# Hybrid convolution, gated-recurrence and attention block with routed expert layers

A Trainium2 kernel in Tile, and a series of changes to it. Each change is traced through the code, then its result is given.

The head streams modulation weights through `head_get`, computes the RMS scale of the sixteen `xs` tiles, and splits each modulated tile into F32R parts `xh` and `xl` for three-matmul products. The input ticks run 4-tile weight slabs through TensorE, while `beside_in` issues convolution taps, modulation sums, recurrence and attention generator steps, and context work between them. The output ticks multiply the split `mix` tiles by `w_out`; after twelve of them `open_out` closes `work` and opens the pools for routing and experts. SBUF tiles share tagged slots such as `t2` (27), `raw` (6) and `kx` (4), and PSUM has four `mm` and four `bg` banks. Tile derives every semaphore from tile accesses, so reads, writes and slot reuse are ordered by the code's data flow.

## The inputs

The reference program's inputs, by name, type and shape:

~~~text
x: float32 [1, 512, 2048]
c: float32 [1, 2048]
ctx: float32 [1, 256, 2048]
c_ctx: float32 [2048]
w_ada: float32 [1, 2048, 12288]
b_ada: float32 [1, 12288]
g_mix: float32 [1, 2048]
g_ffn: float32 [1, 2048]
w_in: float32 [1, 2048, 6656]
conv_w: float32 [1, 31, 512]
conv_b: float32 [1, 512]
conv_ln_g: float32 [1, 512]
conv_ln_b: float32 [1, 512]
na_rpb: float32 [1, 16, 15, 31]
hgrn_lb: float32 [1, 2, 512]
hgrn_norm_g: float32 [1, 512]
w_out: float32 [1, 2048, 2048]
w_router_group: float32 [1, 2048, 4]
b_router_group: float32 [1, 4]
w_router_expert: float32 [1, 2048, 32]
b_router_expert: float32 [1, 32]
w_exp_gate: float32 [1, 32, 2048, 512]
w_exp_up: float32 [1, 32, 2048, 512]
w_exp_down: float32 [1, 32, 512, 2048]
g_final: float32 [2048]
~~~

## The kernel

This version passes the check below. Parts that the changes do not touch are left out, as marked.

~~~python
from collections import deque
from contextlib import ExitStack
import concourse.bass as bass
import concourse.tile as tile
from concourse import mybir
from concourse._compat import with_exitstack
F32 = mybir.dt.float32
F32R = mybir.dt.float32r
BF16 = mybir.dt.bfloat16
U8 = mybir.dt.uint8
AF = mybir.ActivationFunctionType
ALU = mybir.AluOpType
AX = mybir.AxisListType
PSUM = bass.MemoryType.PSUM
P = 128
D = 2048
KT = D // P
T = 512
L = 256
S = T + L
ROWS = 8
CK = 31
HC = 4
NHEAD = 16
NE = 32
NL = 4 + NE
CAP = 64
EPS = 1e-6
RUN = 265
NSTART = 6
LEAD = 2
SUMS = (3, 6, 9)
BUDGET, ATTN, MOST = 0.7, 1.0, 3
NW = 6
SPLITS = {0: (4,), 1: (5,), 2: (6, 7), 4: (8,), 5: (9,), 6: (10, 11), 8: (12,), 9: (13,), 10: (14,), 11: (15,)}
STEPS = (0, 3, 3, 2, 2, 1, 1, 1, 1, 1, 1, 0, 0)
FIRST = (6, 4, 4, 2)
BOTH = ("k", "v", "zf", "zb", "i")
HEAD = ("zf", "zb", "i", "hq", "g")
MIX_ORDER = [0, 1, 2, 3, 12, 13, 14, 15, 4, 5, 6, 7, 8, 9, 10, 11]
@with_exitstack
def hybrid_block_kernel(ctx: ExitStack, tc: tile.TileContext, I, out):
# ... lines 43 to 45 left out
    const = ctx.enter_context(tc.tile_pool(name="const", bufs=1))
    psum = ctx.enter_context(tc.tile_pool(name="psum", bufs=4, space=PSUM))
    def mmbank(name):
        return psum.tile([P, 512], F32, name=name, tag="mm")
    def bank(name):
        return psum.tile([P, 512], F32, name=name, tag="bg")
    s_work, s_x = (ctx.enter_context(ExitStack()) for _ in range(2))
    slab = ctx.enter_context(tc.tile_pool(name="slab", bufs=1))
    work = s_work.enter_context(tc.tile_pool(name="work", bufs=1))
    xpool = s_x.enter_context(tc.tile_pool(name="xpool", bufs=1, side="right"))
    vec = work.tile([P, I["vec"].shape[1]], F32, name="vec")
    nc.sync.dma_start(vec, I["vec"])
    cf = const.tile([P, 256], F32, name="cf")
    nc.sync.dma_start(cf, I["cf"])
    onesc = work.tile([P, P], F32, name="onesc")
    nc.gpsimd.memset(onesc, 1.0 / 512)
    ident = cf[:, 0:128]
    ones = cf[:, 128:256]
    c_in = vec[:, 0:32].rearrange("p (k t) -> p k t", t=2)
    b_ada = vec[:, 32:128]
    g_mix = vec[:, 128:144]
    g_ffn = vec[:, 144:160]
# ... lines 68 to 71 left out
    conv_w = vec[:, 176:300].rearrange("p (c k) -> p c k", k=CK)
    sel = vec[:, 300:302]
    strips = vec[:, 302:306]
    sc = work.tile([P, KT, 2], F32, name="sc")
    nc.scalar.activation(sc, c_in, AF.Silu)
    mods = const.tile([P, 6, KT, 2], F32, name="mods")
    warm = const.tile([P, 1], F32, name="warm")
    def table(f):
        nc.scalar.activation(warm, ones[:, 0:1], f)
    table(AF.Ln)
    def rsqrt_newton(dst, v, r):
        nc.vector.scalar_tensor_tensor(v, v, -0.5, r, op0=ALU.mult, op1=ALU.mult)
        nc.vector.tensor_mul(v, v, r)
        nc.vector.scalar_tensor_tensor(dst, v, 1.5, r, op0=ALU.add, op1=ALU.mult)
    def t2(name, dtype=F32, shape=None):
        return work.tile(shape or [P, 512], dtype, name=name, tag="t2", bufs=27)
    def t1(name, dtype=F32, shape=None):
        return work.tile(shape or [P, 256], dtype, name=name, tag="t1", bufs=7)
    def raw(name, shape=None):
        return slab.tile(shape or [P, 512], F32, name=name, tag="raw", bufs=6)
    def small(name, w=1):
        return work.tile([P, w], F32, name=name, tag=f"s{w}", bufs=8)
    def split_tiles(n):
        return [slab.tile([P, n], F32R, name=name, tag=name, bufs=2) for name in ("wh", "wl")]
    def split(w, n=512, scale=None):
        wh, wl = split_tiles(n)
        if scale:
            nc.scalar.mul(wh, w, scale)
            nc.vector.scalar_tensor_tensor(wl, w, scale, wh.bitcast(F32), op0=ALU.mult, op1=ALU.subtract)
        else:
            nc.scalar.copy(wh, w)
            nc.vector.tensor_sub(wl, w, wh.bitcast(F32))
        return wh, wl
    cs = work.tile([P, KT, 32], F32, name="cs", tag="bias", bufs=2)
    nc.gpsimd.memset(cs, 0.0)
    nc.vector.tensor_copy(cs[:, :, 0:2], sc)
    xs = []
    acc0 = t2("ss_acc")
    for k in range(KT):
        x_t = t2(f"x{k}")
        nc.sync.dma_start(x_t, I["xT"][k])
        xs.append(x_t)
    seq = deque()
    for k in range(KT):
        for q in range(8):
            seq.append(("ada", k, q))
            if q == 3 and k:
                seq.append(("st", k - 1, 1))
            if q == 7:
                seq.append(("st", k, 0))
    seq.append(("st", KT - 1, 1))
    here = {}
    def head_load():
        n, k, q = seq.popleft()
        if n == "st":
            w = raw("w_st")
            nc.sync.dma_start(w[:, 0:384], I["w_st"][k, q])
        else:
            if q in (1, 5):
                w = raw("w_ada")
            elif q in (0, 2, 4):
                w = work.tile([P, 512], F32, name="w_ada", tag="kx", bufs=4)
            else:
                w = t2("w_ada")
            nc.sync.dma_start(w, I["w_ada1"][k, :, 2 * q:2 * q + 2])
        here[n, k, q] = w
    def head_get(*key):
        while seq and (len(here) < 12 or key not in here):
            head_load()
        return here.pop(key)
    for k in range(KT):
        if k == 0:
            nc.scalar.activation(acc0, xs[k], AF.Square)
        else:
            sq = t2("sq")
            nc.scalar.activation(sq, xs[k], AF.Square)
            nc.vector.tensor_add(acc0, acc0, sq)
    xh = xpool.tile([P, KT, S], F32R, name="xh")
    xl = xpool.tile([P, KT, S], F32R, name="xl")
    def head_mm(k, q, acc):
        w = head_get("ada", k, q)
        for i in range(2):
            kt = 2 * q + i
            g = kt % 4
            nc.tensor.matmul(acc[32 * g:32 * g + 32, 0:256], cs[:, kt, :], w[:, 256 * i:256 * i + 256],
                             start=kt < 4, stop=kt >= KT - 4, tile_position=(0, 32 * g))
    def head_mods(k, a_s):
        pm = bank("pm")
        nc.tensor.matmul(pm[:, 0:2], a_s[:, 0:128], sel, start=True, stop=True)
        nc.tensor.matmul(pm[:, 2:4], a_s[:, 128:256], sel, start=True, stop=True)
        t = small("m2", 2)
        nc.vector.tensor_scalar(t, pm[:, 0:2], b_ada[:, 16 + k:17 + k], 1.0, op0=ALU.add, op1=ALU.add)
        nc.vector.tensor_scalar(mods[:, 1, k, :], pm[:, 2:4], b_ada[:, k:k + 1], None, op0=ALU.add)
        nc.vector.tensor_scalar(mods[:, 0, k, :], t, g_mix[:, k:k + 1], None, op0=ALU.mult)
    def modulated(k):
        x_t, a, b = xs[k], mods[:, 0, k, 0:1], mods[:, 1, k, 0:1]
        nc.scalar.activation(xh[:, k, 0:T], x_t, AF.Identity, bias=b, scale=a)
        nc.vector.tensor_scalar(x_t, x_t, a, b, op0=ALU.mult, op1=ALU.add)
        nc.vector.tensor_sub(xl[:, k, 0:T], x_t, xh[:, k, 0:T].bitcast(F32))
    def product(po, h, l, mh_, ml_, first, last):
        nc.tensor.matmul(po, h, mh_, start=first, stop=False)
        nc.tensor.matmul(po, h, ml_, start=False, stop=False)
        nc.tensor.matmul(po, l, mh_, start=False, stop=last)
    ps0 = {}
    prods, wst = deque(), {}
    def start_product(k, u):
        if k == 0:
            ps0[u] = (mmbank if u < 4 else bank)(f"p_start{u}")
        wh, wl = wst[k, u // 3]
        sl = slice(128 * (u % 3), 128 * (u % 3) + 128)
        product(ps0[u], wh[:, sl], wl[:, sl], xh[:, k, 0:T], xl[:, k, 0:T], k == 0, k == KT - 1)
    def run(q, n):
        for _ in range(min(n, len(q))):
            q.popleft()()
    ss = bank("ss")
    nc.tensor.matmul(ss, ones, acc0, start=True, stop=True)
    v0, rstd = t2("v0"), acc0
    nc.vector.tensor_scalar(v0, ss, 1.0 / D, EPS, op0=ALU.mult, op1=ALU.add)
    r0 = t2("r0")
    nc.scalar.activation(r0, v0, AF.Ln)
    nc.scalar.activation(r0, r0, AF.Exp, scale=-0.5)
    rsqrt_newton(rstd, v0, r0)
    a_s = None
    for k in range(KT + 2):
        if k < KT:
            acc = bank("acc")
        for q in range(8):
            if k < KT:
                head_mm(k, q, acc)
            if 1 <= k <= KT and q in (0, 4):
                wst[k - 1, q // 4] = split(head_get("st", k - 1, q // 4)[:, 0:384], 384)
            if q == 1 and 1 <= k <= KT:
                head_mods(k - 1, a_s)
                modulated(k - 1)
            run(prods, 1)
            if 1 <= k <= KT and q in (3, 7):
                half = q // 4
                prods += [lambda u=u, k=k: start_product(k - 1, u) for u in range(3 * half, 3 * half + 3)]
        if k < KT:
            a_s = t1("a_s")
            nc.scalar.copy(a_s, acc[:, 0:256])
        if k < KT:
            nc.vector.tensor_mul(xs[k], xs[k], rstd)
    run(prods, len(prods))
    def context():
        acc = None
        for j, x_t in enumerate(xcs):
            sq = t2("sq", shape=[P, 2, L])
            nc.scalar.activation(sq, x_t, AF.Square)
            if j:
                nc.gpsimd.tensor_tensor(acc, acc, sq, op=ALU.add)
            else:
                acc = sq
            if j % 4 == 3:
                yield 0.1
        yield 0.1
        yield 0.0
        ssc = bank("ssc")
        for j in range(2):
            nc.tensor.matmul(ssc[:, 0:L], ones, acc[:, j], start=j == 0, stop=j == 1)
        v, r = t1("v1"), t1("r1")
        nc.vector.tensor_scalar(v, ssc[:, 0:L], 1.0 / D, EPS, op0=ALU.mult, op1=ALU.add)
        yield 0.3
        nc.scalar.activation(r, v, AF.Ln)
        nc.scalar.activation(r, r, AF.Exp, scale=-0.5)
        yield 0.1
        rsqrt_newton(r, v, r)
        yield 1.0
        rows = r[:, None, :].to_broadcast([P, 2, L])
        for j in range(LEAD + 8):
            if j < 8:
                nc.gpsimd.tensor_tensor(xcs[j], xcs[j], rows, op=ALU.mult)
            j -= LEAD
            if j < 0:
                continue
            for i in range(2):
                k, x_t = 2 * j + i, xcs[j][:, i]
                nc.scalar.activation(x_t, x_t, AF.Identity, bias=mods[:, 1, k, 1:2], scale=mods[:, 0, k, 1:2])
            h, l = (t[:, 2 * j:2 * j + 2, T:S] for t in (xh, xl))
            nc.scalar.copy(h, xcs[j])
            nc.gpsimd.tensor_tensor(l, xcs[j], h.bitcast(F32), op=ALU.subtract)
            yield 0.0
    cmask = work.tile([P, 3, 256], BF16, name="cmask")
    lmask = work.tile([P, 8, P], U8, name="lmask")
    for v in range(3):
        m = t1("cm")
        nc.sync.dma_start(m, I["cmask"][:, v])
        nc.gpsimd.tensor_copy(cmask[:, v], m)
    for v in range(0, 8, 4):
        m = t2("lm", shape=[P, 4, P])
        nc.sync.dma_start(m, I["lmask"][:, v:v + 4])
        nc.gpsimd.tensor_copy(lmask[:, v:v + 4], m)
    mix = {}
    taps = deque()
    stages = deque()
    mod_ops = deque()
    def step(n=1):
        cost, rest = 0.0, []
        for _ in range(n):
            while stages:
                try:
                    y = next(stages[0])
                    cost += y if isinstance(y, float) else 0.2
                    if callable(y):
                        cost += 0.8
                        rest.append(y)
                    break
                except StopIteration:
                    stages.popleft()
        return cost, rest
    def rest_of_mods():
        loads = deque()
        def load(j, kt):
            w = raw("w_ada2")
            nc.sync.dma_start(w, I["w_ada2"][j, :, kt])
            loads.append(w)
        seq = [(j, kt) for j in range(16) for kt in range(KT)]
        ahead = iter(seq)
        accs = {}
        def one(j, kt):
            nxt = next(ahead, None)
            if nxt:
                load(*nxt)
            if kt == 0:
                accs[j] = t2("m_acc")
                nc.vector.tensor_scalar(accs[j], loads.popleft(), sc[:, kt, 0:1], None, op0=ALU.mult)
            else:
                nc.vector.scalar_tensor_tensor(accs[j], loads.popleft(), sc[:, kt, 0:1], accs[j],
                                               op0=ALU.mult, op1=ALU.add)
        def total(j):
            a = accs.pop(j)
            sums = bank("sums")
            for i in range(4):
                nc.tensor.matmul(sums[32 * i:32 * i + 32, 0:128], ones[:, 0:32], a[:, cc(i)], start=True, stop=True,
                                 tile_position=(0, 32 * i))
            rows = t1("rows", shape=[P, 128])
            nc.scalar.copy(rows, sums[:, 0:128])
            yield
            pm = bank("pm")
            nc.tensor.matmul(pm[:, 0:4], rows, strips, start=True, stop=True)
            yield
            which, k0 = j // 4, 4 * (j % 4)
            m = mods[:, 2 + which, k0:k0 + 4, 0]
            nc.vector.tensor_tensor(m, pm[:, 0:4], b_ada[:, 32 + 16 * which + k0:36 + 16 * which + k0], op=ALU.add)
            if which == 2:
                nc.vector.tensor_scalar(m, m, 1.0, None, op0=ALU.add)
                nc.vector.tensor_mul(m, m, g_ffn[:, k0:k0 + 4])
        def first():
            load(*next(ahead))
            load(*next(ahead))
        mod_ops.append(first)
        sums = None
        for j, kt in seq:
            mod_ops.append(lambda j=j, kt=kt: one(j, kt))
            if j and kt in SUMS:
                mod_ops.append(sums)
            if kt == KT - 1:
                sums = lambda g=total(j): next(g, None)
        mod_ops.extend([sums] * 3)
    def conv_in(j, pa_, pg):
        hp = t2("hp")
        nc.scalar.activation(hp, pg, AF.Sigmoid)
        nc.vector.tensor_mul(hp, pa_, hp)
        mix[j] = t2(f"mix{j}")
        def tap(k):
            d = k - CK // 2
            if d == 0:
                nc.vector.tensor_scalar(mix[j], hp, conv_w[:, j, k:k + 1], conv_b[:, j:j + 1], op0=ALU.mult, op1=ALU.add)
                return
            o, i = slice(max(0, -d), T - max(0, d)), slice(max(0, d), T - max(0, -d))
            nc.vector.scalar_tensor_tensor(mix[j][:, o], hp[:, i], conv_w[:, j, k:k + 1], mix[j][:, o],
                                           op0=ALU.mult, op1=ALU.add)
        for k in [CK // 2] + [k for k in range(CK) if k != CK // 2]:
            taps.append(lambda k=k: tap(k))
    def conv_norm(calm):
        tot = t2("ctot")
        for j in range(3):
            nc.gpsimd.tensor_tensor(tot, mix[j + 1], tot if j else mix[0], op=ALU.add)
        yield
        yield
        mu = bank("mu")
        nc.tensor.matmul(mu, onesc, tot, start=True, stop=True)
        yield
        sqs = []
        for j in range(4):
            nc.vector.tensor_tensor(mix[j], mix[j], mu, op=ALU.subtract)
            sqs.append(t2("csq"))
            nc.scalar.activation(sqs[j], mix[j], AF.Square)
            yield
        for j in range(3):
            nc.gpsimd.tensor_tensor(sqs[0], sqs[0], sqs[j + 1], op=ALU.add)
        yield
        yield
        var = bank("var")
        nc.tensor.matmul(var, onesc, sqs[0], start=True, stop=True)
        yield
        v, r = t2("rs_v"), t2("rs_r")
        nc.vector.tensor_scalar(v, var, 1.0, EPS, op0=ALU.mult, op1=ALU.add)
        nc.scalar.activation(r, v, AF.Ln)
        yield
        nc.scalar.activation(r, r, AF.Exp, scale=-0.5)
# ... lines 373 to 375 left out
        for j in range(4):
            nc.gpsimd.tensor_tensor(mix[j], mix[j], r, op=ALU.mult)
            yield
        while not calm():
            yield
        for j in range(4):
            nc.scalar.activation(mix[j], mix[j], AF.Silu, bias=ln_b[:, j:j + 1], scale=ln_g[:, j:j + 1])
    def chunks(t):
        return t.rearrange("p (c t) -> p c t", t=P)
    def cc(c):
        return slice(128 * c, 128 * c + 128)
    def gate_of(pz, pzc):
        f, fc, k, kc = t2("f"), t1("fc"), t2("k"), t1("kc")
        nc.scalar.activation(f, pz, AF.Sigmoid)
        nc.scalar.activation(k, pz, AF.Sigmoid, scale=-1.0)
        nc.scalar.activation(fc, pzc[:, 0:L], AF.Sigmoid)
        nc.scalar.activation(kc, pzc[:, 0:L], AF.Sigmoid, scale=-1.0)
        return f, fc, k, kc
    def context_key(d, fc, kc):
        w = t1("wc")
        a, b = (w[:, L - 2::-1], fc[:, L - 1:0:-1]) if d == 0 else (w[:, 1:L], fc[:, 0:L - 1])
        e = L - 1 if d == 0 else 0
        nc.gpsimd.memset(w[:, e:e + 1], 1.0)
        nc.vector.tensor_tensor_scan(a, b, b, 1.0, op0=ALU.mult, op1=ALU.min)
        nc.vector.tensor_mul(w, w, kc)
        return w
    def gate_in(d, pz, pzc):
        f, fc, k, kc = gate_of(pz, pzc)
        return f, k, context_key(d, fc, kc)
    def copy_in(ps):
        v, vc = t2("iv"), t1("ivc")
        nc.scalar.copy(v, ps[0])
        nc.scalar.copy(vc, ps[1][:, 0:L])
        return v, vc
    def silu_in(pz, name):
        r = t2(name)
        nc.scalar.activation(r, pz, AF.Silu)
        return r
    def hgrn(h, z, vals, q, g):
# ... lines 415 to 419 left out
        A = t2("A")
        X, lv = {}, {}
        def end(d, m):
            return m - 1 if d == 0 else 0
# ... lines 424 to 439 left out
            def rest():
                for d in range(2):
                    n, f, e = near[d], 1 - near[d], end(d, m)
                    nc.vector.tensor_mul(v4(pp[d])[:, :, n], v4(pp[d])[:, :, n],
                                         v4(pp[d])[:, :, f, e:e + 1].to_broadcast(shp))
            return rest
        def products(b, keys, queries, other=0):
            for c in range(4):
                for j in range(2):
                    s_, t_ = 128 * c + 64 * j, 128 * c + 64 * (j ^ other)
                    nc.tensor.matmul(b[64 * j:64 * j + 64, t_:t_ + 64], keys[:, s_:s_ + 64], queries[:, t_:t_ + 64],
                                     start=True, stop=True, tile_position=(0, 64 * j))
        def quarter(t, j, i):
            return t[64 * j:64 * j + 64, :, 64 * i:64 * i + 64]
        def take(b, l):
            for j in range(2):
                if l == 6:
                    nc.scalar.copy(quarter(chunks(A), j, 1 - j), quarter(chunks(b), j, 1 - j))
                    continue
                mk = quarter(lmask, j, j)[:, l:l + 1].to_broadcast([64, 4, 64])
                to, new = quarter(chunks(A), j, j), quarter(chunks(b), j, j)
                if l == 0:
                    nc.vector.tensor_tensor(to, new, mk, op=ALU.mult)
                else:
                    nc.vector.copy_predicated(to, mk, new)
        def level_mm(l):
            b = lv[l] = bank("lv")
            products(b, *X.pop(l), l == 6)
        def level_take(l):
            take(lv.pop(l), l)
# ... lines 470 to 514 left out
        S_ = []
        for d in range(2):
            S_.append(work.tile([P, P], F32, name="S0", tag="st", bufs=4))
# ... lines 518 to 520 left out
        for n in range(4):
# ... lines 522 to 529 left out
            if n < 3:
                for d in range(2):
                    c = order[d][n]
                    s1 = work.tile([P, P], F32, name="S1", tag="st", bufs=4)
# ... lines 534 to 557 left out
    def by_unit(t):
        return t.rearrange("p (r u c) -> p u r c", r=ROWS, c=8)
    def units(t):
        return t.rearrange("p (u r c) -> p u r c", r=ROWS, c=8)
    def bias_of(h):
# ... lines 563 to 568 left out
        B = work.tile([P, 4, 256], F32, name="bias", tag="bias", bufs=2)
# ... lines 570 to 574 left out
        return B
    def pair_of(t, first, second, n=256):
        return bass.AP(tensor=t.tensor, offset=t.offset + first, ap=[list(t.ap[0]), [second - first, 2], [1, n]])
    HALF = (slice(0, 64), slice(64, 128))
    def keys_in(ps):
        kx = [work.tile([P, S], F32R, name="kx", tag="kx", bufs=4) for _ in range(2)]
# ... lines 581 to 590 left out
    def values_in(ps):
        t, c = t2("vT"), t1("vC")
        nc.scalar.copy(units(t), by_unit(ps[0]))
        nc.scalar.copy(c, ps[1][:, 0:L])
        return t, c
    def queries_in(ps):
        qx = [t2(f"qx{h}", F32R) for h in range(2)]
        ql = t2("ql", F32R)
        for h, hs in enumerate(HALF):
            nc.scalar.copy(units(qx[h][hs]), by_unit(ps[0][hs]))
            nc.gpsimd.dma_start(qx[h][HALF[1 - h]], qx[h][hs])
            nc.vector.tensor_tensor(units(ql[hs]), by_unit(ps[0][hs]), units(qx[h][hs].bitcast(F32)), op=ALU.subtract)
        return qx, ql
    def attention(p, kx, vv, qq):
# ... lines 605 to 610 left out
        yield
        va_, vb_, vx = t2("va"), t2("vb"), t1("vx", shape=[P, 128])
        nc.vector.tensor_copy(va_, b[0])
        nc.scalar.copy(vb_, b[1])
        nc.vector.tensor_copy(vx, b[2][:, 0:128])
        vtile = [(va_, vb_, vx)[i // 4][:, cc(i % 4)] for i in range(9)]
        while "q" not in qq:
            yield
        yield
        qx, ql = qq["q"]
        o = None
        U0 = (0, 1, 3, 4)
        sS, sums, ptS = {}, {}, {}
        for n in range(7):
            j = n - 3
            if j >= 0:
                if o is None:
                    o = bank("o")
                for t in range(4):
                    vt = vtile[U0[j] + 2 * t] if t < 2 else vtile[5 + t]
                    for h, hs in enumerate(HALF):
                        nc.tensor.matmul(o[hs, cc(j)], vt[:, hs], ptS[j, h][:, cc(t)], start=t == 0, stop=t == 3,
                                         tile_position=(0, 64 * h))
            j = n - 1
            if 0 <= j < 4:
                for h in range(2):
                    rs = small("rs")
                    nc.vector.reciprocal(rs, sums[j, h])
                    nc.scalar.mul(sS[j, h], sS[j, h], rs)
            if n < 4:
                u = 64 * U0[n]
                scs = [bank("sc") for _ in HALF]
                for h in range(2):
                    nc.tensor.matmul(scs[h], qx[h][:, cc(n)], pair_of(kx[h], u, T), start=True, stop=False)
                for h, hs in enumerate(HALF):
                    nc.tensor.matmul(scs[h], ql[hs, cc(n)], pair_of(kx[h][hs], u, T), start=False, stop=True)
                for h, s_ps in enumerate(scs):
                    s_ = sS[n, h] = t2("s")
                    nm, sm = small("nm"), small("sm")
                    v = (0, 1, 1, 2)[n]
                    nc.vector.tensor_tensor_reduce(s_.rearrange("p (a b) -> p a b", a=2),
                                                   s_ps.rearrange("p (a b) -> p a b", a=2),
                                                   pair_of(bias[h], 256 * v, 768), -1.0, 3.0e38,
                                                   op0=ALU.add, op1=ALU.min, accum_out=nm)
                    nc.scalar.activation(s_, s_, AF.Exp, bias=nm, scale=-1.0, accum_out=sm)
                    sums[n, h] = sm
            j = n - 2
            if 0 <= j < 4:
                for h in range(2):
# ... lines 660 to 663 left out
                    if h:
                        nc.scalar.copy(x, pt)
                    else:
                        nc.vector.tensor_copy(x, pt)
            yield ATTN
        mix[4 + p] = t2(f"mix{4 + p}")
        nc.vector.tensor_copy(by_unit(mix[4 + p]), units(o))
        yield
    order = unit_order()
    jobs = deque()
    got = {}
    count = {"conv": 0, "h": 0, "p": 0}
    def finish(n, ps):
        if n == "a":
            got["a"] = ps[0]
        elif n == "gate":
            conv_in(count["conv"], got["a"], ps[0])
            count["conv"] += 1
# ... lines 682 to 700 left out
    def add_tick(load, mm, scale=None):
        ticks.append((load, mm, scale))
# ... lines 703 to 707 left out
            def load(w, q=q):
                nc.sync.dma_start(w, I["w_in"][u - NSTART, :, 4 * q:4 * q + 4])
# ... lines 710 to 728 left out
    TWO = (slice(0, NL), slice(64, 64 + NL))
    waiting = deque()
    def out_tile(dt, po):
        xt = ob["xt"].pop(dt)
# ... lines 733 to 741 left out
        waiting.append((dt, xt))
        while waiting and (dt % 2 or dt == KT - 2):
            k, x_ = waiting.popleft()
            sl = TWO[k % 2]
            nc.tensor.matmul(pl["log"][sl], ob["wrs"][:, k], x_, start=k < 2, stop=k >= KT - 2,
                             tile_position=(0, sl.start))
        if dt == KT - 1:
            rows = pt.rearrange("p (t d) -> p t d", t=4)
            sqs = [ob["pool"].tile([P, P], F32, name="sq", tag="sq", bufs=4) for _ in range(4)]
# ... lines 751 to 761 left out
        for t in range(4):
            sq = ob["pool"].tile([P, P], F32, name="sq", tag="sq", bufs=4)
# ... lines 764 to 771 left out
                def load(w, dt=dt, q=q):
                    nc.sync.dma_start(w, I["w_out"][dt, :, 4 * q:4 * q + 4])
                def mm(wh, wl, dt=dt, q=q):
                    if q == 0:
                        banks[dt] = mmbank("po")
                    po = banks[dt]
                    for i in range(4):
                        m = MIX_ORDER[4 * q + i]
                        product(po, wh[:, cc(i)], wl[:, cc(i)], mh[m], ml[m], q == 0 and i == 0, q == 3 and i == 3)
                    if q == 3:
                        jobs.append(lambda: stages.append(out_tile(dt, po)))
# ... lines 783 to 785 left out
    def refill(n):
        while len(loaded) < n and pending:
            w = raw("w")
            pending.popleft()(w)
            loaded.append(w)
    def tick(beside):
        refill(3)
        if not parts:
            parts.append(split(loaded.popleft(), scale=ticks[0][2]))
            refill(3)
        load, mm, _ = ticks.popleft()
        if loaded:
            nxt = loaded.popleft()
            later = lambda: parts.append(split(nxt, scale=ticks[0][2]))
        else:
            later = lambda: None
        wh, wl = parts.popleft()
        later()
        n = len(jobs)
        mm(wh, wl)
        beside(n)
    for l, _, _ in ticks:
        pending.append(l)
    refill(3)
    parts.append(split(loaded.popleft()))
    xcs = []
    for k in range(0, KT, 2):
        xcs.append(t2(f"xc{k}", shape=[P, 2, L]))
        nc.sync.dma_start(xcs[-1], I["cT"][:, k:k + 2])
    for u in range(NSTART):
        finish(order[u][0], (ps0[u], None))
    rest_of_mods()
    normed, calm = [None], [False]
    ctx_steps = context()
    def beside_in(i, n):
        run(jobs, n)
        cost, rest = step(1)
        cost += next(ctx_steps, 0.0)
        spare = (3.9 if order[NSTART + i // 4][0] in BOTH else 2.6) - 0.6 - cost
        ops = max(0, int(spare / BUDGET))
        m = min(ops, (2 if i % 2 == 0 else 1) if taps else MOST)
        run(mod_ops, m)
        run(taps, ops - m)
        for f in rest:
            f()
        if not taps and normed[0] is None and count["conv"] == 4 and i > 20:
            normed[0] = conv_norm(lambda: calm[0])
        elif normed[0] and i % 2 == 0:
            calm[0] = order[NSTART + i // 4][0] == "q" and i % 4 == 2
            next(normed[0], None)
    for i in range(n_in):
        tick(lambda n: beside_in(i, n))
    s_x.close()
    xres = ctx.enter_context(tc.tile_pool(name="xres", bufs=1, side="right"))
    xr = xres.tile([P, 4, D], F32, name="xr", tag="x")
    mixs = ctx.enter_context(tc.tile_pool(name="mixs", bufs=1, side="right"))
    ga1, B2, A2, ga2 = (mods[:, i, :, 0] for i in (2, 3, 4, 5))
    def four(which, name, dtype=F32):
        return mixs.tile([P, 4, 512], dtype, name=name, tag=f"m{which}")
    def split_mix(*at):
        for n in at:
            q, m = n // 4, MIX_ORDER[n]
            if n % 4 == 0:
                halves[q] = [four(2 * q + j, "mx", F32R) for j in range(2)]
            mh[m], ml[m] = (t[:, n % 4] for t in halves[q])
            nc.scalar.copy(mh[m], mix[m])
            (nc.gpsimd if 4 <= n < 15 else nc.vector).tensor_tensor(ml[m], mix[m], mh[m].bitcast(F32), op=ALU.subtract)
    def open_out():
        s_work.close()
        kp = ob["keep"] = ctx.enter_context(tc.tile_pool(name="keep", bufs=1))
        iota = ob["iota"] = kp.tile([P, 516], F32, name="iota")
        nc.sync.dma_start(iota, I["iota"])
        ob["ga2b"] = kp.tile([P, D], F32, name="ga2b")
        ob["g_fin"] = kp.tile([P, KT], F32, name="g_fin")
        nc.sync.dma_start(ob["g_fin"], I["g_fin"])
        ob["s_w"] = ctx.enter_context(ExitStack())
        ob["wpool"] = ob["s_w"].enter_context(tc.tile_pool(name="wpool", bufs=NW))
        ob["s_ob"] = ctx.enter_context(ExitStack())
        p = ob["pool"] = ob["s_ob"].enter_context(tc.tile_pool(name="ob", bufs=1))
        ob["tri"] = p.tile([P, 2, P], BF16, name="tri")
        nc.gpsimd.memset(ob["tri"][:, 1], 1.0)
        ob["ssq"] = p.tile([P, 4, KT], F32, name="ssq")
        cl = ob["cl"] = p.tile([P, NL], F32, name="cl")
        ob["xt"] = {}
        wr = p.tile([P, KT, NL], F32, name="wr")
        nc.sync.dma_start(wr, I["w_r"])
        tri = p.tile([P, P], F32, name="tri32")
        nc.sync.dma_start(tri, I["tri"])
        nc.gpsimd.tensor_copy(ob["tri"][:, 0], tri)
        ob["rev"] = p.tile([P, NL], F32, name="rev")
        nc.sync.dma_start(ob["rev"], I["rev"])
        br = p.tile([P, NL], F32, name="br")
        nc.sync.dma_start(br, I["b_r"].to_broadcast([P, NL]))
        wrs = ob["wrs"] = p.tile([P, KT, NL], F32, name="wrs")
        nc.gpsimd.tensor_tensor(wrs, wr, A2[:, :, None].to_broadcast([P, KT, NL]), op=ALU.mult)
        nc.gpsimd.tensor_tensor(wr, wr, B2[:, :, None].to_broadcast([P, KT, NL]), op=ALU.mult)
        def constant():
            ws = p.tile([P, NL], F32, name="ws")
            nc.vector.tensor_reduce(ws, wr.rearrange("p k n -> p n k"), axis=AX.X, op=ALU.add)
            yield
            pcn = bank("pcn")
            nc.tensor.matmul(pcn[:, 0:NL], ones, ws, start=True, stop=True)
            nc.vector.tensor_tensor(cl, pcn[:, 0:NL], br, op=ALU.add)
            yield
        ob["constant"] = constant()
    def load_xt(dt):
        xt = ob["xt"][dt] = ob["pool"].tile([P, T], F32, name="xt", tag="xt", bufs=6)
        nc.sync.dma_start(xt, I["xT"][dt])
    def rows(t, k, n):
        return t[:, 0:2 * k * n // 512].rearrange("p a (b n) -> p (a b) n", n=n).rearrange("p (e k) n -> p e k n", e=2)
    wseq = deque()
    def add(name, e, k, nk, o, n):
        v = I[name][e:e + 2].rearrange("e (k p) n -> p e k n", p=P)
        wseq.append((nk, n, v[:, :, k:k + nk, o:o + n]))
# ... lines 900 to 918 left out
    def load_weights(n=1000):
        while places and wseq and n:
            n -= 1
            at = places.popleft()
            if at not in until or total - len(wseq) < until[at]:
                nk, c, v = wseq.popleft()
                if at == "w":
                    w = ob["wpool"].tile([P, 4, 512], F32, name="w", tag="w")
                elif at == "m":
                    w = moe.tile([P, 4, 512], F32, name="wm", tag="wm")
                else:
                    w = four(at, "w")
                w = rows(w, nk, c)
                for j in range(2):
                    nc.sync.dma_start(w[:, j], v[:, j])
                wtiles.append((w, at))
    def next_w():
        places.extend(used)
        used.clear()
        load_weights()
        w, at = wtiles.popleft()
        used.append(at)
        return w
    def beside_out(i, n):
        run(jobs, n)
        if i < 12:
            step(1)
            run(mod_ops, len(mod_ops))
            if i == 11:
                step(1000)
            split_mix(*SPLITS.get(i, ()))
            if i == 11:
                open_out()
        else:
            if i == 12:
                for dt in range(4):
                    load_xt(dt)
            if i >= 16 and i % 4 == 0:
                load_xt(i // 4)
            if i in (14, 15):
                next(ob["constant"])
            else:
                step(1)
            if i >= 16 and i % 4 == 2 and i < 16 + 4 * NW:
                load_weights(1)
            if i > 48 and i % 4 == 0:
                load_weights(2)
            if i == n_out - 2:
                table(AF.Sqrt)
                logs = ob["pool"].tile([P, T], F32, name="logs", tag="xt", bufs=6)
                adder = ob["pool"].tile([P, NL], F32, name="adder")
                nc.gpsimd.memset(logs, 0.0)
                nc.gpsimd.tensor_tensor(adder, ident[:, TWO[0]], ident[:, TWO[1]], op=ALU.add)
                ob["logs"] = logs, adder
    while taps:
        run(taps, 1)
    split_mix(*range(4))
    n_out = len(ticks)
    for i in range(n_out):
        tick(lambda n: beside_out(i, n))
    run(jobs, len(jobs))
    step(1000)
    keep, rt, iota, ga2b = ob["keep"], ob["pool"], ob["iota"], ob["ga2b"]
    def tiny(name, shape, dtype=F32, pool=None):
        return (pool or rt).tile([P] + shape, dtype, name=name)
    def rsqrt4(sums, new):
        v, r = new("q_v"), new("q_r")
        nc.vector.tensor_scalar(v, sums, 1.0 / D, EPS, op0=ALU.mult, op1=ALU.add)
        nc.scalar.activation(r, v, AF.Sqrt)
        nc.vector.reciprocal(r, r)
        return v, r
    def token_parts(n, engine=nc.vector):
        c, t = n // 4, n % 4
        x_ = xr[:, t, 512 * c:512 * c + 512]
        if ob["parts"]:
            h, l = ob["parts"][:, n % 2], ob["parts"][:, 2 + n % 2]
        elif n % 4 < 2:
            h, l = split_tiles(512)
        else:
            h, l = (slab.tile([P, 512], F32R, name="part", tag="raw", bufs=6) for _ in range(2))
        nc.scalar.copy(h, x_)
        engine.tensor_tensor(l, x_, h.bitcast(F32), op=ALU.subtract)
        return h, l
# ... lines 1002 to 1005 left out
    rst = keep.tile([P, 4], F32, name="rst")
# ... lines 1007 to 1012 left out
    def gate_rows(a, b):
        if a:
            nc.scalar.copy(ga2_[:, a:b], ga2[:, a:b])
        for k in range(a, b):
            nc.tensor.matmul(held[k // 4][:, cc(k % 4)], (ga2_ if a else ga2)[:, k:k + 1].to_broadcast([P, P]), ident,
                             start=True, stop=True)
# ... lines 1019 to 1025 left out
    def bc(ap, n):
        return ap[:, :, None].to_broadcast([P, 4, n])
    def by_group(ap):
        return ap.rearrange("p t (g e) -> p t g e", g=4)
    def over(ap):
        return ap[:, :, :, None].to_broadcast([P, 4, 4, 8])
# ... lines 1032 to 1072 left out
    place = keep.tile([P, 4, NE], F32, name="place")
    nc.vector.scalar_tensor_tensor(place, pp[:, 0:4 * NE].rearrange("p (t e) -> p t e", t=4), 1.0, take,
                                   op0=ALU.add, op1=ALU.mult)
    aux = keep.tile([P, 4, 1 + NE], F32, name="aux")
    def weights():
        gs, den = tiny("gs", [4], pool=keep), tiny("den", [4, 4], pool=keep)
        nc.vector.tensor_reduce(gs, eg, axis=AX.X, op=ALU.add)
        nc.vector.tensor_scalar(den, e2, 1.0, None, op0=ALU.add)
        nc.vector.tensor_tensor(den, den, bc(gs, 4), op=ALU.mult)
        nc.vector.reciprocal(den, den)
        nc.vector.tensor_tensor(den, den, gh, op=ALU.mult)
        nc.vector.tensor_tensor(by_group(oh2), by_group(oh2), over(e2), op=ALU.mult)
        nc.vector.tensor_tensor(oh1, oh1, oh2, op=ALU.add)
        nc.vector.tensor_tensor(by_group(aux[:, :, 1:]), by_group(oh1), over(den), op=ALU.mult)
        nc.vector.tensor_copy(aux[:, :, 0], iota[:, 512:516])
    ob["s_ob"].close()
    s_moe = ctx.enter_context(ExitStack())
    moe = s_moe.enter_context(tc.tile_pool(name="moe", bufs=1))
    places.append("m")
    turn = deque([held[0], held[1]])
    def prod():
        turn.rotate()
        return turn[0]
    def gather(g):
        oh = moe.tile([P, 4, 4, CAP], F32R, name="oh", tag="oh", bufs=1)
# ... lines 1098 to 1107 left out
        for n in range(16):
# ... lines 1109 to 1122 left out
            if n == 3:
# ... lines 1124 to 1127 left out
                norm = moe.tile([P, 256], F32, name="norm", tag="norm", bufs=1)
                nc.scalar.copy(norm, pr[:, 0:256])
            if t == 3:
                for i in range(4):
                    k = 4 * c + i
                    h = moe.tile([P, 256], F32, name="hg", tag="hg", bufs=16)
# ... lines 1134 to 1139 left out
    fs = keep.tile([P, 4, 5], F32, name="fs")
    def square(t, i, x):
        nc.scalar.activation(raw("fsq")[:, 0:x.shape[1]], x, AF.Square, accum_out=fs[:, t, i:i + 1])
    def gather_next(g):
        nonlocal coming, slots
        coming = gather(g)
        slots = next(coming)
        steps(STEPS[0])
    def steps(n):
        for _ in range(n):
            next(coming)
    def combine(oht, c, o, n, hl, last=False, ts=range(4)):
        x = xf.get(c)
        if x is None:
# ... lines 1154 to 1163 left out
    def expert_pair(e, oh, hs):
# ... lines 1165 to 1168 left out
        for name in ("w1", "w3"):
# ... lines 1170 to 1186 left out
            if name == "w1":
# ... lines 1188 to 1195 left out
                tw = moe.tile([P, 2], F32, name="tw", tag="tw", bufs=2)
# ... lines 1197 to 1201 left out
                oht = slab.tile([P, T], F32R, name="oht", tag="raw", bufs=6)
# ... lines 1203 to 1209 left out
        at = slab.tile([P, 512], F32, name="at", tag="raw", bufs=6)
        nc.scalar.copy(at, pt)
        def down(c, o, n):
            pd = prod()
            w, nk = None, 0
            for f in range(4):
                if w is None or f - f0 == w.shape[2]:
                    w, f0 = next_w(), f
                for j in range(2):
                    nc.tensor.matmul(pd[64 * j:64 * j + 64, 0:n], at[:, 128 * f + 64 * j:128 * f + 64 * j + 64],
                                     w[:, j, f - f0], start=f == 0, stop=f == 3, tile_position=(0, 64 * j))
            return pd[:, 0:n]
        def scaled(pd, c, o, n):
            ys = raw("ys")[:, 0:n]
            nc.vector.scalar_tensor_tensor(ys, pd, tw[:, 1:2], ga2b[:, 512 * c + o:512 * c + o + n], op0=ALU.mult, op1=ALU.mult)
            return ys
# ... lines 1226 to 1250 left out
    def gain(a, b):
        for k in range(4 * a, 4 * b):
            nc.tensor.matmul(gf[k // 4][:, cc(k % 4)], ob["g_fin"][:, k:k + 1].to_broadcast([P, P]), ident, start=True, stop=True)
    coming = gather(0)
    slots = next(coming)
    any_i = keep.tile([1, 1], mybir.dt.int32, name="any_i")
    def overflow():
        far = raw("far", [P, 4, NE])
        nc.vector.tensor_scalar(far, place, float(CAP), None, op0=ALU.is_gt)
        any_p = keep.tile([P, 1], F32, name="any_p")
# ... lines 1261 to 1264 left out
        any_f = keep.tile([1, 1], F32, name="any_f")
        nc.vector.tensor_reduce(any_f, pn[0:1, 0:P], axis=AX.X, op=ALU.max)
        nc.vector.tensor_copy(any_i, any_f)
        yield
    def gate():
        for q in (2, 3):
            nc.scalar.copy(ga2b[:, 512 * q:512 * q + 512], held[q])
# ... lines 1272 to 1280 left out
    fin = keep.tile([P, 4, 4], F32, name="fin")
    def final():
        nc.vector.tensor_reduce(fin[:, 0], fs, axis=AX.X, op=ALU.add)
        rsqrt_newton(fin[:, 3], *rsqrt4(fin[:, 0], lambda n: fin[:, 1 if n == "q_v" else 2]))
# ... lines 1285 to 1289 left out
    ov = s_ov.enter_context(tc.tile_pool(name="ov", bufs=1))
    def big(shape, name):
        return ov.tile([P] + shape, F32, name=name, tag="big", bufs=2)
    with tc.If(flag > 0):
        far = ov.tile([P, 4, NE], F32, name="far")
        nc.vector.tensor_scalar(far, place, float(CAP), None, op0=ALU.is_gt)
        nc.vector.tensor_tensor(far, far, aux[:, :, 1:], op=ALU.mult)
        hT = ov.tile([P, KT, T], F32, name="hT")
# ... lines 1298 to 1304 left out
        ce = ov.tile([P, 1], F32, name="ce")
        nc.vector.memset(ce, 0.0)
        with tc.For_i(0, NE, 1) as e:
            here_ = ov.tile([P, NE], F32, name="here")
            nc.vector.tensor_scalar(here_, iota[:, 0:NE], ce, None, op0=ALU.is_equal)
            nc.vector.tensor_scalar(ce, ce, 1.0, None, op0=ALU.add)
            pick = ov.tile([P, 4, NE], F32, name="pick")
            nc.vector.tensor_tensor(pick, far, here_[:, None, :].to_broadcast([P, 4, NE]), op=ALU.mult)
            we = ov.tile([P, 4], F32, name="we")
# ... lines 1314 to 1353 left out
    last = ctx.enter_context(tc.tile_pool(name="last", bufs=4))
    for t in range(4):
        o_ = last.tile([P, D], F32, name="o", tag="o")
# ... lines 1357 to 1362 left out
def constants():
# ... lines 1364 to 1388 left out
    rev = np.tile(np.concatenate([np.arange(4, 0, -1), np.tile(np.arange(8, 0, -1), 4)]), (P, 1)).astype(np.float32)
# ... lines 1390 to 1393 left out
    def tiles(v):
        return np.ascontiguousarray(v.reshape(-1, P).T)
# ... lines 1396 to 1420 left out
def unit_order():
    conv = [u for j in range(4) for u in (("a", j), ("gate", 4 + j))]
    head = [[("zf", 40 + h), ("zb", 44 + h), ("i", 36 + h), ("hq", 32 + h), ("g", 48 + h)] for h in range(HC)]
    o = conv[:6] + head[0][3:4] + conv[6:] + head[0][4:] + head[0][:3]
    for h in range(1, HC):
        o += head[h]
    for p in range(8):
        o += [("k", 16 + p), ("v", 24 + p), ("q", 8 + p)]
    return o
_INS = ["x", "c", "ctx", "c_ctx", "w_ada", "b_ada", "g_mix", "g_ffn", "w_in", "conv_w", "conv_b", "conv_ln_g",
        "conv_ln_b", "na_rpb", "hgrn_lb", "hgrn_norm_g", "w_out", "w_router_group", "b_router_group",
        "w_router_expert", "b_router_expert", "w_exp_gate", "w_exp_up", "w_exp_down", "g_final"]
_OUTS = [((1, T, D), "float32")]
def kernel(**inputs):
# ... lines 1435 to 1442 left out
    aps = {n: nc.dram_tensor(n, a.shape, _mybir.dt.from_np(a.dtype), kind="ExternalInput").ap()
           for n, a in arrays.items()}
    shape, dtype = _OUTS[0]
    o = nc.dram_tensor("out_0_dram", shape, _mybir.dt.from_np(_np.dtype(dtype)), kind="ExternalOutput").ap()
# ... lines 1447 to 1451 left out
~~~

## The check

Each version is built for the chip and then run in the instruction-level simulator with its race detector on. The run must end, and the outputs must be finite and agree with the reference within bounds. A version can fail by a data race (a PSUM bank conflict among them), a semaphore race, a deadlock, NaN or inf, wrong values, a read of memory that it has not written, or a refusal by the build. The simulator fills memory that was never written with NaN and refuses most reads of bytes that still belong to an earlier tile. Tile gives a tile its slot at its first write; tiles of one tag take their slots in the order in which the code first writes them, while other ready work may be reordered; a deadlock over slots is found when the kernel is built.

## Change 1, to the kernel above

~~~diff
--- before.py
+++ after.py
@@ -27,6 +27,7 @@
 CAP = 64
 EPS = 1e-6
 RUN = 265
+AHEAD = 20
 NSTART = 6
 LEAD = 2
 SUMS = (3, 6, 9)
@@ -113,13 +114,7 @@
         xs.append(x_t)
     seq = deque()
     for k in range(KT):
-        for q in range(8):
-            seq.append(("ada", k, q))
-            if q == 3 and k:
-                seq.append(("st", k - 1, 1))
-            if q == 7:
-                seq.append(("st", k, 0))
-    seq.append(("st", KT - 1, 1))
+        seq += [("ada", k, q) for q in range(8)] + [("st", k, q) for q in range(2)]
     here = {}
     def head_load():
         n, k, q = seq.popleft()
@@ -127,25 +122,28 @@
             w = raw("w_st")
             nc.sync.dma_start(w[:, 0:384], I["w_st"][k, q])
         else:
-            if q in (1, 5):
+            if q == 1:
                 w = raw("w_ada")
-            elif q in (0, 2, 4):
+            elif q in (0, 4):
                 w = work.tile([P, 512], F32, name="w_ada", tag="kx", bufs=4)
             else:
                 w = t2("w_ada")
             nc.sync.dma_start(w, I["w_ada1"][k, :, 2 * q:2 * q + 2])
         here[n, k, q] = w
     def head_get(*key):
-        while seq and (len(here) < 12 or key not in here):
+        while seq and (len(here) < AHEAD or key not in here):
             head_load()
         return here.pop(key)
+    ss = bank("ss")
     for k in range(KT):
-        if k == 0:
-            nc.scalar.activation(acc0, xs[k], AF.Square)
+        sq = t2("sq")
+        nc.scalar.activation(sq, xs[k], AF.Square)
+        if k % 4 == 0:
+            acc0 = sq
         else:
-            sq = t2("sq")
-            nc.scalar.activation(sq, xs[k], AF.Square)
             nc.vector.tensor_add(acc0, acc0, sq)
+        if k % 4 == 3:
+            nc.tensor.matmul(ss, ones, acc0, start=k == 3, stop=k == KT - 1)
     xh = xpool.tile([P, KT, S], F32R, name="xh")
     xl = xpool.tile([P, KT, S], F32R, name="xl")
     def head_mm(k, q, acc):
@@ -191,28 +189,28 @@
     nc.scalar.activation(r0, v0, AF.Ln)
     nc.scalar.activation(r0, r0, AF.Exp, scale=-0.5)
     rsqrt_newton(rstd, v0, r0)
-    a_s = None
-    for k in range(KT + 2):
-        if k < KT:
-            acc = bank("acc")
+    def head_rows(k):
+        acc = bank("acc")
         for q in range(8):
-            if k < KT:
-                head_mm(k, q, acc)
-            if 1 <= k <= KT and q in (0, 4):
-                wst[k - 1, q // 4] = split(head_get("st", k - 1, q // 4)[:, 0:384], 384)
-            if q == 1 and 1 <= k <= KT:
-                head_mods(k - 1, a_s)
-                modulated(k - 1)
-            run(prods, 1)
-            if 1 <= k <= KT and q in (3, 7):
-                half = q // 4
-                prods += [lambda u=u, k=k: start_product(k - 1, u) for u in range(3 * half, 3 * half + 3)]
-        if k < KT:
-            a_s = t1("a_s")
-            nc.scalar.copy(a_s, acc[:, 0:256])
-        if k < KT:
-            nc.vector.tensor_mul(xs[k], xs[k], rstd)
-    run(prods, len(prods))
+            head_mm(k, q, acc)
+        a_s = t1("a_s")
+        nc.scalar.copy(a_s, acc[:, 0:256])
+        return a_s
+    def head_tile(k):
+        nc.vector.tensor_mul(xs[k], xs[k], rstd)
+        for half in range(2):
+            wst[k, half] = split(head_get("st", k, half)[:, 0:384], 384)
+    a_s = head_rows(0)
+    head_tile(0)
+    for k in range(KT):
+        head_mods(k, a_s)
+        modulated(k)
+        if k + 1 < KT:
+            a_s = head_rows(k + 1)
+        for u in range(NSTART):
+            start_product(k, u)
+        if k + 1 < KT:
+            head_tile(k + 1)
     def context():
         acc = None
         for j, x_t in enumerate(xcs):
@@ -638,13 +636,11 @@
                     nc.vector.reciprocal(rs, sums[j, h])
                     nc.scalar.mul(sS[j, h], sS[j, h], rs)
             if n < 4:
-                u = 64 * U0[n]
-                scs = [bank("sc") for _ in HALF]
-                for h in range(2):
-                    nc.tensor.matmul(scs[h], qx[h][:, cc(n)], pair_of(kx[h], u, T), start=True, stop=False)
                 for h, hs in enumerate(HALF):
-                    nc.tensor.matmul(scs[h], ql[hs, cc(n)], pair_of(kx[h][hs], u, T), start=False, stop=True)
-                for h, s_ps in enumerate(scs):
+                    s_ps = bank("sc")
+                    u = 64 * U0[n]
+                    nc.tensor.matmul(s_ps, qx[h][:, cc(n)], pair_of(kx[h], u, T), start=True, stop=False)
+                    nc.tensor.matmul(s_ps, ql[hs, cc(n)], pair_of(kx[h][hs], u, T), start=False, stop=True)
                     s_ = sS[n, h] = t2("s")
                     nm, sm = small("nm"), small("sm")
                     v = (0, 1, 1, 2)[n]
~~~

The change issues the head tile by tile with loads up to `AHEAD` = 20, sums the squares in groups of four into `ss`, and pairs each head's two score matmuls in `attention`. Two things are to be checked: whether the `ss` that `v0` is computed from holds the squares of all sixteen `xs` tiles, and whether the `t2`, `kx` and `raw` slots suffice for twenty outstanding loads.

In the squares loop, `acc0 = sq` at `k % 4 == 0` starts a new tile for each group of four, and `nc.tensor.matmul(ss, ones, acc0, start=k == 3, stop=k == KT - 1)` adds the four groups into one bank. The unchanged lines after `run` come next: `ss = bank("ss")` binds the name to a second bank, and `nc.tensor.matmul(ss, ones, acc0, start=True, stop=True)` fills it. By then `acc0` is the tile begun at `k == 12`, holding the squares of tiles 12 to 15. `v0` reads the second bank, so 512 of 2048 squares are divided by `D`; nothing reads the first bank.

Twenty loads are two rounds of ten: 10 `t2`, 4 `kx` and 6 `raw` tiles. With sixteen `xs` and `rstd`, which is `acc0`, `t2` holds 27 of 27; `kx` has 4 slots and `raw` 6. The slots suffice.

`rsqrt_newton` refines against the same short `v0`, so it keeps the error. `rstd` lacks twelve tiles' squares, is about twice too large for tiles of like size, and multiplies every `xs[k]`: the values are wrong.

Verdict: it gives wrong values.

Result: the version gave wrong values.

~~~text
output 0 (1, 512, 2048): relative error 4.816e-01 (under 2e-2 is asked for); farthest at (0, 95, 1910): -5.827061176300049 for -59.64616012573242
~~~

## Change 2, to the kernel above

~~~diff
--- before.py
+++ after.py
@@ -638,13 +638,11 @@
                     nc.vector.reciprocal(rs, sums[j, h])
                     nc.scalar.mul(sS[j, h], sS[j, h], rs)
             if n < 4:
-                u = 64 * U0[n]
-                scs = [bank("sc") for _ in HALF]
-                for h in range(2):
-                    nc.tensor.matmul(scs[h], qx[h][:, cc(n)], pair_of(kx[h], u, T), start=True, stop=False)
                 for h, hs in enumerate(HALF):
-                    nc.tensor.matmul(scs[h], ql[hs, cc(n)], pair_of(kx[h][hs], u, T), start=False, stop=True)
-                for h, s_ps in enumerate(scs):
+                    s_ps = bank("sc")
+                    u = 64 * U0[n]
+                    nc.tensor.matmul(s_ps, qx[h][:, cc(n)], pair_of(kx[h], u, T), start=True, stop=False)
+                    nc.tensor.matmul(s_ps, ql[hs, cc(n)], pair_of(kx[h][hs], u, T), start=False, stop=True)
                     s_ = sS[n, h] = t2("s")
                     nm, sm = small("nm"), small("sm")
                     v = (0, 1, 1, 2)[n]
~~~

The change makes `attention` allocate one `sc` bank per head and issue that head's two score matmuls together, directly before its reduction and exponential. Two things are to be checked: whether each head's `qx` and `ql` products still accumulate into one bank before `tensor_tensor_reduce` reads it, and whether the `bg` slots, with `o` held, come free in the new order of first writes.

`s_ps = bank("sc")` is a [P, 512] F32 tile, 2 KiB per partition, so one whole PSUM bank. The `qx[h]` matmul has `start=True, stop=False` and the `ql[hs, cc(n)]` matmul `start=False, stop=True`; each writes 128 partitions by 2 × 256 columns. By the Trainium skill's PSUM page, the first clears the bank's written bits and overwrites, and a later matmul without that flag adds where the bits are set. No matmul on that bank stands between them. `tensor_tensor_reduce` reads `s_ps`, so Tile makes it wait for both: it sees the full sum.

The `bg` tag has four slots. The first writes keep their order: `o` at `n == 3`, then the bank of `h` = 0, then that of `h` = 1. What moves is the reduction of `h` = 0, now issued before the second bank's first write, so the pair needs one free slot where it needed two. `o` holds one, `pm` in `total` can hold one across a yield, and `mu` in `conv_norm` a third. One slot remains, and its only reader depends on nothing from the other head.

Verdict: it passes the check.

Result: the version passed the check.

## Change 3, on top of change 2

~~~diff
--- before.py
+++ after.py
@@ -30,7 +30,9 @@
 NSTART = 6
 LEAD = 2
 SUMS = (3, 6, 9)
-BUDGET, ATTN, MOST = 0.7, 1.0, 3
+TICK, TICK2, SPLIT, OP, MOST = 2.75, 4.15, 0.85, 0.95, 3
+STEP, LEVEL, ATTN = 0.3, 3.0, -0.7
+JOB = {"gate": 0.7, "zf": 1.4, "zb": 1.4, "k": 2.2, "q": 1.4}
 NW = 6
 SPLITS = {0: (4,), 1: (5,), 2: (6, 7), 4: (8,), 5: (9,), 6: (10, 11), 8: (12,), 9: (13,), 10: (14,), 11: (15,)}
 STEPS = (0, 3, 3, 2, 2, 1, 1, 1, 1, 1, 1, 0, 0)
@@ -261,19 +263,22 @@
         m = t2("lm", shape=[P, 4, P])
         nc.sync.dma_start(m, I["lmask"][:, v:v + 4])
         nc.gpsimd.tensor_copy(lmask[:, v:v + 4], m)
+    lastc = const.tile([P, KT + KT + 4], F32, name="lastc")
+    nc.gpsimd.tensor_copy(lastc[:, 0:KT], sc[:, :, 0])
+    nc.gpsimd.tensor_copy(lastc[:, KT:2 * KT], b_ada[:, 80:96])
+    nc.gpsimd.tensor_copy(lastc[:, 2 * KT:], strips)
     mix = {}
     taps = deque()
     stages = deque()
-    mod_ops = deque()
+    mod_ops, late_ops = deque(), deque()
     def step(n=1):
         cost, rest = 0.0, []
         for _ in range(n):
             while stages:
                 try:
                     y = next(stages[0])
-                    cost += y if isinstance(y, float) else 0.2
+                    cost += y if isinstance(y, float) else LEVEL if callable(y) else STEP
                     if callable(y):
-                        cost += 0.8
                         rest.append(y)
                     break
                 except StopIteration:
@@ -293,7 +298,7 @@
             if nxt:
                 load(*nxt)
             if kt == 0:
-                accs[j] = t2("m_acc")
+                accs[j] = t2("m_acc") if j < 12 else ob["pool"].tile([P, 512], F32, name="m_acc", tag="m_acc", bufs=2)
                 nc.vector.tensor_scalar(accs[j], loads.popleft(), sc[:, kt, 0:1], None, op0=ALU.mult)
             else:
                 nc.vector.scalar_tensor_tensor(accs[j], loads.popleft(), sc[:, kt, 0:1], accs[j],
@@ -304,7 +309,7 @@
             for i in range(4):
                 nc.tensor.matmul(sums[32 * i:32 * i + 32, 0:128], ones[:, 0:32], a[:, cc(i)], start=True, stop=True,
                                  tile_position=(0, 32 * i))
-            rows = t1("rows", shape=[P, 128])
+            rows = t1("rows", shape=[P, 128]) if j < 12 else ob["pool"].tile([P, 128], F32, name="rows", tag="rows")
             nc.scalar.copy(rows, sums[:, 0:128])
             yield
             pm = bank("pm")
@@ -322,12 +327,14 @@
         mod_ops.append(first)
         sums = None
         for j, kt in seq:
-            mod_ops.append(lambda j=j, kt=kt: one(j, kt))
-            if j and kt in SUMS:
-                mod_ops.append(sums)
+            ops = mod_ops if j < 12 else late_ops
+            ops.append(lambda j=j, kt=kt: one(j, kt))
+            if j % 12 and kt in SUMS:
+                ops.append(sums)
             if kt == KT - 1:
                 sums = lambda g=total(j): next(g, None)
-        mod_ops.extend([sums] * 3)
+                if j in (11, 15):
+                    ops.extend([sums] * 3)
     def conv_in(j, pa_, pg):
         hp = t2("hp")
         nc.scalar.activation(hp, pg, AF.Sigmoid)
@@ -815,15 +822,24 @@
     rest_of_mods()
     normed, calm = [None], [False]
     ctx_steps = context()
+    room = [0.0]
     def beside_in(i, n):
         run(jobs, n)
         cost, rest = step(1)
         cost += next(ctx_steps, 0.0)
-        spare = (3.9 if order[NSTART + i // 4][0] in BOTH else 2.6) - 0.6 - cost
-        ops = max(0, int(spare / BUDGET))
-        m = min(ops, (2 if i % 2 == 0 else 1) if taps else MOST)
+        if n:
+            cost += JOB.get(order[NSTART + (i - 1) // 4][0], 0.0)
+        room[0] = min(room[0], 0.0) + (TICK2 if order[NSTART + i // 4][0] in BOTH else TICK) - SPLIT - cost
+        ops = max(0, int(room[0] / OP + 0.5))
+        if i >= n_in - 8:
+            ops = max(ops, -(-len(mod_ops) // (n_in - i)))
+        if taps:
+            m = ops // 2
+            run(taps, ops - m)
+        else:
+            m = ops = min(ops, MOST)
         run(mod_ops, m)
-        run(taps, ops - m)
+        room[0] -= OP * ops
         for f in rest:
             f()
         if not taps and normed[0] is None and count["conv"] == 4 and i > 20:
@@ -953,6 +969,7 @@
                     load_xt(dt)
             if i >= 16 and i % 4 == 0:
                 load_xt(i // 4)
+            run(late_ops, 1 if i % 3 == 0 else 2)
             if i in (14, 15):
                 next(ob["constant"])
             else:
~~~

The change re-paces `beside_in`, adds a constant tile `lastc`, and moves the last four modulation groups into `late_ops`, run during the output projection. Two things are to be checked: whether `sc`, `strips` and `b_ada`, as `one` and `total` read them for `j` >= 12, are still allocated after `s_work.close()`, and whether `late_ops` is empty before `gate_rows` reads `ga2`.

`sc` and `vec` are tiles of `work`, and `b_ada` and `strips` are slices of `vec`. At `i == 11` `open_out` begins with `s_work.close()`, and `keep`, `wpool` and `ob["pool"]` are opened in the space given up. `late_ops` first runs at `i == 12`, where `one` for `j` = 12 executes `nc.vector.tensor_scalar(accs[j], loads.popleft(), sc[:, kt, 0:1], None, op0=ALU.mult)`. `lastc` is filled, but no line reads it.

A tile's release waits for all its accessors, so `sc` waits for the 64 `one` operations of `j` 12 to 15, and `vec` for their `total` steps. `accs[12]` is the first `m_acc` tile of `ob["pool"]`, and that `tensor_scalar` is its first write. It needs space that `work` gives up when `sc` is released; `sc` is released after that same instruction. The circle is closed, and the build finds a deadlock.

The second place holds: `late_ops` has 64 + 9 + 3 = 76 entries, and ticks 12 to 63 offer 18 × 1 + 34 × 2 = 86, so it empties at `i == 57`, ahead of `gate_rows`.

Verdict: it deadlocks.

Result: the version deadlocked.

~~~text
DeadlockException: Deadlock detected!
  line 1462, in kernel: with _tile.TileContext(nc) as tc:
~~~
